# A change to a kernel

A Trainium2 kernel in Tile. Each change is traced through the code before it is run; then its result is given, and at the end why.

## The inputs

From the reference program:

~~~python
D_MODEL = 1024
BATCH = 1
SEQ = 1024
DEPTH = 1
DEC_BATCH = 8
DEC_SEQ = 8
PAST_LEN = 8192
PAGE_SIZE = 128
SGU_WIDTH = D_MODEL
SGU_GROUPS = 4
SGU_CHUNK = 128
MLSTM_WIDTH = D_MODEL
MLSTM_HEADS = 4
MLSTM_DK = MLSTM_WIDTH // MLSTM_HEADS
MLSTM_DV = MLSTM_WIDTH // MLSTM_HEADS
MLSTM_CHUNK = 128
POOL_WIDTH = D_MODEL
POOL_WINDOWS = (2, 4, 8, 16)
POOL_GROUPS = 4
POOL_BUF = 15
N_BRANCH = 3
EPS = 1e-6
IN_SIZES = (N_BRANCH * D_MODEL, SGU_WIDTH, SGU_WIDTH, SGU_WIDTH,
            MLSTM_WIDTH, MLSTM_WIDTH, MLSTM_WIDTH, MLSTM_WIDTH, MLSTM_WIDTH,
            MLSTM_HEADS, MLSTM_HEADS, POOL_WIDTH, POOL_WIDTH)
N_IN = sum(IN_SIZES)
kernel_name = "gated_sgu_mlstm_pool_decoder_step"
_first_inputs = setup_inputs
_narrow_inputs = setup_inputs
~~~

The reference program's inputs, by name, type and shape:

~~~text
x_prompt: float32 [1, 1024, 1024]
x_sample: float32 [8, 8, 1024]
c_prompt: float32 [1, 1024]
c_sample: float32 [8, 1024]
state_mlstm_C: float32 [1, 8, 4, 256, 256]
state_mlstm_n: float32 [1, 8, 4, 256]
state_mlstm_m: float32 [1, 8, 4]
state_pool: float32 [1, 8, 15, 1024]
w_mod: float32 [1, 1024, 3072]
b_mod: float32 [1, 3072]
norm_g: float32 [1, 1024]
w_in: float32 [1, 1024, 13320]
b_if: float32 [1, 8]
sgu_ln_g: float32 [1, 1024]
sgu_ln_b: float32 [1, 1024]
w_sgu: float32 [1, 4, 128, 128]
b_sgu: float32 [1, 4, 128]
mlstm_norm_g: float32 [1, 1024]
w_pool: float32 [1, 4, 256, 256]
pool_scale: float32 [1, 1024]
w_br_a: float32 [1, 1024, 1024]
w_br_b: float32 [1, 1024, 1024]
w_br_c: float32 [1, 1024, 1024]
w_out: float32 [1, 1024, 1024]
final_norm_g: float32 [1024]
~~~

## The kernel

This version passes the check below. Parts that the changes do not touch are left out, as marked.

~~~python
import numpy as np
import concourse.bacc as bacc
import concourse.bass as bass
import concourse.tile as tile
from concourse import mybir
from concourse.bass_utils import run_bass_kernel_spmd
F32 = mybir.dt.float32
F32R = mybir.dt.float32r
AF = mybir.ActivationFunctionType
ALU = mybir.AluOpType
PSUM = bass.MemoryType.PSUM
DRAM = bass.MemoryType.DRAM
D = 1024
TP = 1024
NB = 8
TS = 64
T = TP + TS
NH = 4
KT = 8
EPS = 1e-6
NEG = -1e30
GROUPS = ((0, 364), (364, 362), (726, 362))
WINDOWS = (2, 4, 8, 16)
PB = 15
SW = 1088
# ... lines 26 to 82 stand in the diff
        self.nc = tc.nc
        self.i = ins
        self.o = outs
        self.V = tc.nc.vector
        self.A = tc.nc.scalar
        self.G = tc.nc.gpsimd
# ... lines 89 to 94 stand in the diff
        return f"{s}_{self.uid}"
    def slot(self, shape, dt=F32, name="s"):
        n = int(np.prod(shape[1:]))
        assert n <= SW, shape
        t = self.slots.tile([128, SW], dt, tag="s", name=self.nm(name))
        v = t[: shape[0], :n]
        if len(shape) == 3:
            v = v.rearrange("p (a b) -> p a b", b=shape[2])
        elif len(shape) == 4:
            v = v.rearrange("p (a b c) -> p a b c", b=shape[2], c=shape[3])
        return v
    def ps(self):
        return self.psum.tile([128, 512], F32, tag="ps", name=self.nm("ps"))
    def const(self, shape, name, dt=F32):
        return self.consts.tile(shape, dt, name=name)
    def cload(self, key, shape=None, src=None):
        src = self.i[key] if src is None else src
        t = self.const(list(shape or src.shape), "c_" + key)
        self.S.dma_start(t, src)
        return t
    def split(self, src, hi, lo):
        self.A.copy(hi, src)
        self.V.tensor_tensor(out=lo, in0=src, in1=hi.bitcast(F32), op=ALU.subtract)
# ... lines 118 to 122 left out
        self.G.tensor_tensor(out=y, in0=x, in1=self.mhalf[:p, :n], op=ALU.pow)
    def rsqrt_end(self, y, x, t):
        self.V.scalar_tensor_tensor(out=t, in0=y, scalar=-0.5, in1=x, op0=ALU.mult, op1=ALU.mult)
        self.V.tensor_tensor(out=t, in0=t, in1=y, op=ALU.mult)
        self.V.scalar_tensor_tensor(out=y, in0=t, scalar=1.5, in1=y, op0=ALU.add, op1=ALU.mult)
    def tick(self, n=1):
        for _ in range(n):
            while self.side:
                try:
                    next(self.side[0])
                    break
                except StopIteration:
                    self.side.pop(0)
            else:
                return
    def drain(self):
        while self.side:
            self.tick()
    def prep_some(self, panel, u, total):
        want = -(-NQ * (u + 2) // max(1, total - 1))
# ... lines 143 to 161 stand in the diff
            for k in range(nk):
                if hook is not None:
                    hook(k)
# ... lines 165 to 170 stand in the diff
        for u, (f, g) in enumerate(units):
            p = self.ps()
            for k in range(nk):
# ... lines 174 to 213 stand in the diff
                self.body()
    def dtile(self, shape, name):
        return self.dram.tile(shape, F32, name=name)
    def body(self):
# ... lines 218 to 236 stand in the diff
            for n in range(4):
                pan["br", x, n] = st.add(i["w_br"][x * 4 + n])
        for n in range(4):
            pan["out", n] = st.add(i["w_out"][n])
        self.pan = pan
        self.qd = self.dtile([8, 128, T], "qd")
        self.kd = self.dtile([8, 128, T], "kd")
# ... lines 244 to 261 stand in the diff
        bview = lambda ap: ap.rearrange("p (b j) -> p b j", j=8)
# ... lines 263 to 267 left out
        raws, wsp, pmod, xs, xsp = {}, {}, {}, {}, {}
        panels = (4, 5, 6, 7, 0, 1, 2, 3)
        def mod_load():
# ... lines 271 to 273 left out
            for j in range(0, KT, m):
                S.dma_start(raws[n][j // 4][:, j % 4 : j % 4 + m], i["w_mod"][panels[n]][:, j : j + m, :])
        def x_load():
# ... lines 277 to 283 stand in the diff
        ng = self.cload("norm_gT")
# ... lines 285 to 298 left out
        A.activation(sc, cT, AF.Tanh, scale=0.5)
        V.scalar_tensor_tensor(out=sc, in0=sc, scalar=1.0, in1=cT, op0=ALU.add, op1=ALU.mult)
        V.tensor_scalar(sc, sc, 0.5, None, ALU.mult)
        A.copy(self.scs[:, :, 0:9], sc)
        V.tensor_tensor(out=self.scs[:, :, 32:41], in0=sc, in1=self.scs[:, :, 0:9].bitcast(F32), op=ALU.subtract)
# ... lines 304 to 307 left out
        w0, w1 = self.pan["q", 0], self.pan["q", 1]
        sums, rows, turned, sw, rb = [], [], [], [], []
# ... lines 310 to 331 left out
            t = self.tmp.tile([64, PW], F32, tag="smp", name=self.nm("smp"), bufs=2)
# ... lines 333 to 376 left out
        def mms(part):
            n = nxt(part)
            w, k = (w0, w1)[n // KT], n % KT
            if part == "high" and k == 0:
                sums.append([self.ps() for _ in range(6)])
            ah, al = xsp[k]
            for u in range(6):
# ... lines 384 to 393 stand in the diff
                m = 128 if t < 8 else 64
                PE.matmul(p[:m, t : t + 1], acc[0][:, t * 128 : t * 128 + m], ones, start=True, stop=True)
# ... lines 396 to 402 left out
        def rms_rows():
            rb.append(self.slot([128, T], name="rb"))
            for b in range(3):
# ... lines 406 to 412 left out
                A.copy(rb[0][:, b * 512 : b * 512 + n], p[:, :n])
        def h_scale(eng):
            x = xs[nxt("hs")]
# ... lines 416 to 423 stand in the diff
            hl = self.slot([128, T], F32R, name="hlo")
            A.activation(hh[:, :TP], x[:, :TP], AF.Identity, bias=sm[:, k, 0:1])
            A.copy(hh[:, smp], x[:, smp])
# ... lines 427 to 435 stand in the diff
            A.copy(self.scs2[:, :, 0:9], sm)
            V.tensor_tensor(out=self.scs2[:, :, 32:41], in0=sm, in1=self.scs2[:, :, 0:9].bitcast(F32), op=ALU.subtract)
        def shift_mm():
# ... lines 439 to 447 stand in the diff
        def shift_turn():
            t = turned.pop(0)
# ... lines 450 to 464 left out
        def finish_rows(n):
            for f in range(2):
                G.tensor_tensor(out=rows[n][f], in0=rows[n][f], in1=rb[0], op=ALU.mult)
            yield
            for f in range(2):
                r = rows[n][f]
                A.activation(r[:, :TP], r[:, :TP], AF.Identity, bias=sw[n][:, f, 0:1])
                V.tensor_tensor(out=bview(r[:, smp]), in0=bview(r[:, smp]), in1=bcol(sw[n][:, f, 1:9]), op=ALU.add)
                G.dma_start(self.qd[2 * n + f], r)
                yield
            rows[n] = None
            if n:
                self.scs2 = None
                rb.clear()
# ... lines 479 to 488 left out
        self.st.ahead = 1
# ... lines 490 to 497 stand in the diff
            g0, w = GROUPS[g]
            if g == 0:
                st[f] = self.slot([128, T], name="row")
            if scale is None:
                self.A.copy(st[f][:, g0 : g0 + w], ps)
            else:
                self.A.mul(st[f][:, g0 : g0 + w], ps, scale)
            if g == 2:
                self.G.dma_start(dst[2 * n + f], st.pop(f))
        return evac
    def gen_gate(self):
        i, V, S, PE = self.i, self.V, self.S, self.PE
        row = self.slot([9, D], name="gate")
        bm = self.slot([9, D], name="bgate")
        S.dma_start(bm, i["bmodg"].partition_broadcast(9))
        def load(n):
            if n == 4:
                return None
            w = []
            for j in range(2):
                raw = self.slot([128, 4, 256], name="wg")
                S.dma_start(raw, i["w_mod"][8 + n][:, j * 4 : j * 4 + 4, :])
                w.append([raw, None, None])
            return w
# ... lines 522 to 544 left out
    def inputs_of_mixers(self):
        i, V, A, G, S = self.i, self.V, self.A, self.G, self.S
# ... lines 547 to 560 left out
        self.n0 = self.cload("state_nT")
        self.ngc = self.cload("mnorm_gT")
# ... lines 563 to 570 stand in the diff
        V.tensor_scalar(self.bsgu, self.bsgu, 0.5, None, ALU.mult)
        V.tensor_scalar(self.ngc, self.ngc, 0.5, None, ALU.mult)
        V.tensor_scalar(self.psc, self.psc, 0.5, None, ALU.mult)
        self.drain()
        self.va = [self.slot([128, D], name="va") for _ in range(9)]
        for n in range(4):
            def evac(t, src, n=n):
                m = src.shape[0]
                A.activation(self.va[t][:m, n * 256 : n * 256 + 256], src, AF.Gelu_apprx_tanh)
            self.a_panel(self.pan["va", n], self.h, self.hs, evac)
# ... lines 581 to 588 stand in the diff
            if n == 0:
                self.side += [self.gen_gates(), self.gen_gate()]
        for n in range(4):
            self.a_panel(self.pan["ob", n], self.h, self.hs, self.evac_tok(n, self.od, "tanh"))
        self.hs = None
        self.drain()
    def evac_tok(self, n, dst, kind):
        V, A = self.V, self.A
        st = {}
        def evac(t, src):
            m = src.shape[0]
            if t % 4 == 0:
                st[0] = self.slot([128, 4, 256], name="tok")
            out = st[0][:m, t % 4, :]
            v = src[:, :256]
            if kind == "copy":
                if m == 64:
                    V.tensor_copy(out, v)
                else:
                    A.copy(out, v)
            else:
                A.activation(out, v, AF.Tanh, scale=0.5)
            if src.shape[1] > 256:
                A.copy(self.gsb[:m, t, :], src[:, 256:264])
            cs = slice(n * 256, n * 256 + 256)
            if t == 8:
                self.G.dma_start(dst[TP:T, cs], out)
            elif t % 4 == 3:
                r0 = (t - 3) * 128
                self.G.dma_start(dst[r0 : r0 + 512, cs].rearrange("(c p) f -> p c f", p=128), st[0])
        return evac
    def gen_ln(self):
        i, V, G, S = self.i, self.V, self.G, self.S
# ... lines 622 to 649 left out
    def gen_sgu(self):
        V, G, PE = self.V, self.G, self.PE
        for f in range(8):
# ... lines 653 to 658 stand in the diff
                    for j in range(4):
                        PE.matmul(p[:, j * 128 : j * 128 + 128], self.va[b * 4 + j][:, fs], self.w_sguT[:, g, :],
# ... lines 661 to 665 left out
                else:
                    PE.matmul(p[:, :64], self.va[8][:64, fs], self.w_sguS[:, g, :], start=True, stop=True)
                    V.scalar_tensor_tensor(
# ... lines 669 to 675 stand in the diff
        i, V, A, G, PE, S = self.i, self.V, self.A, self.G, self.PE, self.S
        row = lambda nm_: self.slot([NH, T], name=nm_)
# ... lines 678 to 681 left out
        for which, dst in ((0, ir), (1, fr)):
# ... lines 683 to 691 left out
        ab = row("ab")
        V.scalar_tensor_tensor(out=ab, in0=fr, scalar=-1.0, in1=fr, op0=ALU.mult, op1=ALU.max)
        A.activation(ab, ab, AF.Exp, scale=-1.0)
        yield
        A.activation(ab, ab, AF.Ln, bias=1.0)
        V.scalar_tensor_tensor(out=fr, in0=fr, scalar=0.0, in1=ab, op0=ALU.min, op1=ALU.subtract)
# ... lines 698 to 701 left out
        V.tensor_tensor(out=ir, in0=ir, in1=b, op=ALU.subtract)
# ... lines 703 to 718 left out
        def view(r, p):
            o, c, l, j = p
            return r[:, o : o + c * l].rearrange("p (c l) -> p c l", l=l)
# ... lines 722 to 730 left out
        V.tensor_tensor(out=dec, in0=mc[:, :16], in1=me, op=ALU.subtract)
        A.activation(dec, dec, AF.Exp)
        G.dma_start(self.decd, dec)
        V.tensor_tensor(out=mns, in0=me[:, 8:16], in1=b[:, TP + 7 : T : 8], op=ALU.add)
        G.dma_start(self.o["m_s"], mns)
        yield
        wi = ng
# ... lines 738 to 742 left out
        V.tensor_tensor(out=b, in0=b, in1=m, op=ALU.add)
        A.activation(b, b, AF.Exp, scale=-1.0)
# ... lines 745 to 755 left out
        self.cols = self.const([128, 3, 9, NH], "cols")
# ... lines 757 to 769 left out
        S.dma_start(self.decb, self.decd.partition_broadcast(128))
# ... lines 771 to 776 stand in the diff
            w = WINDOWS[g]
            wp = self.slot([128, 2, 256], name="wp")
            S.dma_start(wp, i["w_pool"][g])
            wsl = self.slot([128, 2, 2, 256], F32R, name="wpsplit")
            self.split(wp, wsl[:, 0], wsl[:, 1])
            pbs, pss = {}, {}
            def evac_p(f, gr, ps, g=g, pbs=pbs, pss=pss):
# ... lines 784 to 790 stand in the diff
                    G.tensor_copy(pss[f][:, :, 0:PB], sp)
                np_ = min(n, TP - g0)
                A.copy(pbs[f][:, 16 + g0 : 16 + g0 + np_], ps[:, :np_])
# ... lines 794 to 802 stand in the diff
                    bufs = [self.slot([128, 16 + TP], name="pa") for _ in range(2 if w > 2 else 1)]
                    sbufs = [self.tmp.tile([128, 8, 23], F32, tag="psa", name=self.nm("psa"), bufs=2) for _ in bufs]
# ... lines 805 to 827 left out
                    hi = self.slot([128, T], F32R, name="phi")
                    lo = self.slot([128, T], F32R, name="plo")
                    self.split(po, hi, lo)
# ... lines 831 to 836 stand in the diff
                        fs = slice(f * 128, f * 128 + 128)
                        for k in range(2):
                            ah, al = pooled[k]
# ... lines 840 to 848 left out
                if g == 3:
# ... lines 850 to 900 stand in the diff
                g0, w = GROUPS[g]
                if g == 0:
                    st[f] = self.slot([128, T], name="mg")
                A.activation(st[f][:, g0 : g0 + w], ps, AF.Tanh, scale=0.5)
                if g == 2:
                    G.dma_start(self.mgd[2 * n + f], st.pop(f))
            if n < 11:
# ... lines 908 to 913 stand in the diff
                self.h = None
# ... lines 915 to 927 left out
        raw = self.slot([128, T], name="yraw")
# ... lines 929 to 942 left out
        def hook(k):
            if k > 0:
                self.prep_load(x)
                if k > 1:
                    self.prep_split(x)
        return hook
    def lstm_tail(self, c, m, t1, st6, den):
        V, G = self.V, self.G
# ... lines 951 to 955 left out
        V.tensor_tensor(out=r, in0=den[:m], in1=self.cols[:m, 1, c, :], op=ALU.max)
        V.reciprocal(r, r)
        V.tensor_tensor(out=v, in0=r, in1=r, op=ALU.mult)
        V.tensor_tensor(out=v, in0=v, in1=mv[:m, :, 1], op=ALU.mult)
        V.tensor_scalar(v, v, EPS, None, ALU.add)
        self.rsqrt(rs, v, rt)
        V.tensor_tensor(out=rs, in0=rs, in1=r, op=ALU.mult)
# ... lines 963 to 966 left out
    def lstm_out(self, m, t1, t0):
        V, G, PE = self.V, self.G, self.PE
# ... lines 969 to 984 left out
    def gen_prompt(self):
        V, A, G, PE, S = self.V, self.A, self.G, self.PE, self.S
# ... lines 987 to 1114 left out
        i, V, A, G, PE, S = self.i, self.V, self.A, self.G, self.PE, self.S
# ... lines 1116 to 1125 left out
        V.tensor_tensor(out=rb[:m, 0], in0=rb[:m, 0], in1=self.masks.unsqueeze(1).to_broadcast([m, NH, m]), op=ALU.add)
# ... lines 1127 to 1137 left out
        V.tensor_tensor(out=E[:, 1], in0=p[:m, : NH * m].rearrange("p (h t) -> p h t", t=m), in1=E[:, 0], op=ALU.mult)
# ... lines 1139 to 1146 left out
        kh = self.slot([64, NH, 256], F32R, name="kh")
# ... lines 1148 to 1182 left out
        def load(n):
            if n >= 16:
                return
            h, b2 = divmod(n, 4)
            Ct = pair[n] = self.slot([128, 2, 2, 258], name="C0")
            for b in range(2):
                S.dma_start(Ct[:, b, :, 0:256], i["state_C"][2 * b2 + b, h].rearrange("(d p) e -> p d e", p=128))
            G.tensor_copy(Ct[:, :, :, 256], self.n0[:, h, 2 * b2 : 2 * b2 + 2, :])
            G.memset(Ct[:, :, :, 257:258], 0.0)
# ... lines 1192 to 1211 left out
            u = self.tmp.tile([64, PW], F32, tag="smp", name=self.nm("smp"), bufs=2)
# ... lines 1213 to 1252 left out
        t2 = self.slot([64, NH, 256], name="t2")
# ... lines 1254 to 1262 left out
    def finish(self):
        i, V, A, G, S = self.i, self.V, self.A, self.G, self.S
# ... lines 1265 to 1268 left out
        for xi, x in enumerate((2, 0, 1)):
            for n in range(4):
# ... lines 1271 to 1299 left out
                else:
                    y = (2, 0, 1)[xi + 1]
                    self.drain()
# ... lines 1303 to 1313 left out
        gs = self.slot([64, D], name="gs")
# ... lines 1315 to 1345 left out
        for n in range(4):
            cs = slice(n * 256, n * 256 + 256)
            def evac(t, src, n=n, cs=cs):
                m = src.shape[0]
                gt = gp if t < 8 else gs
                x = xo[t][:m, cs]
# ... lines 1352 to 1361 stand in the diff
                        final(order[order.index(t) - 1], 1)
                    final(t, 0)
                G.tensor_tensor(out=x, in0=x, in1=fg[:m, cs], op=ALU.mult)
            self.a_panel(self.pan["out", n], acts, mstack, evac, order=order if n == 3 else range(9))
        final(order[-1], 1)
_BLOCKS = (("mg", 0, 12), ("u", 3072, 4), ("va", 4096, 4), ("za", 5120, 4), ("q", 6144, 4), ("k", 7168, 4),
# ... lines 1368 to 1370 left out
for _name, _c0, _cnt in _BLOCKS:
# ... lines 1372 to 1377 stand in the diff
)
Builder.PLAN_1 = (
    "rW13SeSM1CPP3MS3PCfRTSgMCgPWSvRgTMgCRTvRTPzmWRmsmgPmPWmWgPRRmtms3R3WmW3tr"
)
def _layout(x):
    a = {k: np.asarray(v) for k, v in x.items()}
    f = np.float32
    L = {}
# ... lines 1386 to 1401 left out
    L["bmodg"] = bm[2048:]
    feat = lambda v: v.reshape(8, 128).T
# ... lines 1404 to 1409 stand in the diff
    L["w_out"] = panels(a["w_out"][0])
# ... lines 1411 to 1445 left out
_OUTS = {"y": (T, D), "C_p": (NH, 256, 256), "n_p": (128, NH, 2), "m_p": (NH, 1), "pool_p": (128, 8, PB),
         "C_s": (NB, NH, 256, 256), "n_s": (128, NH, 8, 2), "m_s": (NH, 8), "pool_s": (128, 8, 8, PB),
# ... lines 1448 to 1454 stand in the diff
        ins[k] = nc.dram_tensor(f"in_{k}_dram", v.shape, mybir.dt.from_np(v.dtype), kind="ExternalInput").ap()
    for n, (k, s) in enumerate(_OUTS.items()):
# ... lines 1457 to 1474 left out
~~~

## The check

Each version is built for the chip and then run in the instruction-level simulator with its race detector on. The run must end, and the outputs must be finite and agree with the reference within bounds. A version can fail by a data race, a semaphore race, a deadlock, NaN or inf, wrong values, a read of memory that it has not written, or a refusal by the build. The simulator fills memory that was never written with NaN and refuses most reads of bytes that still belong to an earlier tile. Tile gives a tile its slot at its first write; tiles of one tag take their slots in the order in which the code first writes them, while other ready work may be reordered; a deadlock over slots is found when the kernel is built.

## Change 1, to the kernel above

~~~diff
--- before.py
+++ after.py
@@ -26,57 +26,108 @@
 QK = 2
 NQ = KT // QK
 PW = 264
+HT = 272
 class Stream:
+    RAW = 7
+    UNITS = 8
     def __init__(self, kb):
         self.kb = kb
         self.queue = []
         self.loads = []
+        self.steps = []
         self.nload = 0
         self.nprep = 0
+        self.live = 0
+        self.units = 0
         self.ahead = 3
-    def add(self, src, cols=256):
-        p = dict(src=src, cols=cols, hi=None, lo=None, done=0)
+        self.defer = False
+        self.pending = None
+    def add(self, src, cols=256, seven=False):
+        p = dict(src=src, cols=cols, seven=seven, u=[], raw={}, x=None)
         self.queue.append(p)
-        for q in range(NQ):
-            self.loads.append([p, q, None])
+        n = len(self.loads)
+        for q in range(4):
+            self.loads.append((p, q))
+        for j in range(7 if seven else 4):
+            self.steps.append((p, j, n + ((1, 3, 3, 4, 4, 4, 4)[j] if seven else j + 1)))
         return p
+    def raw(self, name):
+        self.live += 1
+        return self.kb.wraw.tile([128, 528], F32, tag="raw", name=self.kb.nm(name))
     def load(self):
         if self.nload >= len(self.loads):
             return
-        ent = self.loads[self.nload]
-        p, q, _ = ent
-        t = self.kb.wraw.tile([128, QK, PW], F32, tag="raw", name=f"raw{self.nload}")
-        self.kb.nc.sync.dma_start(t[:, :, : p["cols"]], p["src"][:, q * QK : (q + 1) * QK, :])
-        ent[2] = t
+        p, q = self.loads[self.nload]
+        t = p["raw"][q] = self.raw("raw")
+        if p["seven"]:
+            kh, f = ((0, 0), (0, 1), (1, 1), (1, 0))[q]
+            self.kb.nc.sync.dma_start(t[:, :512], p["src"][kh, f])
+        else:
+            c = p["cols"]
+            self.kb.nc.sync.dma_start(t[:, : 2 * c].rearrange("p (k c) -> p k c", c=c), p["src"][:, q * 2 : q * 2 + 2, :])
         self.nload += 1
-    def step(self, between=None):
-        if self.nprep >= len(self.loads):
+    def fetch(self, want):
+        while self.nload < min(want, len(self.loads)):
+            if self.live >= self.RAW - 1 and self.nload >= self.steps[self.nprep][2]:
+                p, j, _ = self.steps[self.nprep]
+                if self.live >= self.RAW or (p["seven"] and p["x"] is None):
+                    return
+            self.load()
+    def flush(self):
+        if self.pending is not None:
+            lo, src, hi = self.pending
+            self.pending = None
+            self.kb.V.tensor_tensor(out=lo, in0=src, in1=hi.bitcast(F32), op=ALU.subtract)
+    def step(self):
+        if self.nprep >= len(self.steps):
             return
-        while self.nload < min(self.nprep + self.ahead, len(self.loads)):
-            self.load()
-        p, q, t = self.loads[self.nprep]
+        self.flush()
         kb = self.kb
-        n = p["cols"]
-        if p["hi"] is None:
-            p["hi"] = kb.wsp.tile([128, KT, PW], F32R, tag="whi", name=f"whi{self.nprep}")
-            p["lo"] = kb.wsp.tile([128, KT, PW], F32R, tag="wlo", name=f"wlo{self.nprep}")
-        sl = slice(q * QK, (q + 1) * QK)
-        hi = p["hi"][:, sl, :n]
-        kb.A.copy(hi, t[:, :, :n])
-        if between is not None:
-            between()
-        kb.V.tensor_tensor(out=p["lo"][:, sl, :n], in0=t[:, :, :n], in1=hi.bitcast(F32), op=ALU.subtract)
-        p["done"] += 1
-        self.loads[self.nprep][2] = None
+        p, j, need = self.steps[self.nprep]
+        self.fetch(need + self.ahead - 1)
+        raw = p["raw"]
+        n = 512 if p["seven"] else 2 * p["cols"]
+        V = kb.V
+        if p["seven"]:
+            b = lambda q: raw[q][:, :512]
+            if j == 1:
+                p["x"] = self.raw("sum")
+            x = None if p["x"] is None else p["x"][:, :512]
+            if j == 1:
+                V.tensor_tensor(out=x, in0=b(1), in1=b(2), op=ALU.add)
+            elif j == 2:
+                V.tensor_tensor(out=x, in0=x, in1=b(0), op=ALU.subtract)
+            elif j == 4:
+                V.tensor_tensor(out=b(1), in0=b(0), in1=b(1), op=ALU.subtract)
+            elif j == 6:
+                V.tensor_tensor(out=x, in0=b(3), in1=x, op=ALU.subtract)
+            src = x if j in (1, 2, 6) else b((0, 0, 0, 3, 1, 2)[j])
+            self.live -= (0, 0, 0, 0, 2, 1, 2)[j]
+        else:
+            src = raw[j][:, :n]
+            self.live -= 1
+        hi, lo = (kb.wsp.tile([128, 528], F32R, tag="u", name=kb.nm(x))[:, :n] for x in ("whi", "wlo"))
+        kb.A.copy(hi, src)
+        self.units += 1
+        p["u"].append((hi, lo))
+        self.pending = (lo, src, hi)
+        if not self.defer:
+            self.flush()
         self.nprep += 1
-        while self.nload < min(self.nprep + self.ahead, len(self.loads)):
-            self.load()
-    def need(self, p):
-        while p["done"] < NQ:
+        if self.nprep < len(self.steps):
+            self.fetch(self.steps[self.nprep][2] + self.ahead - 1)
+    def need(self, p, n=None):
+        n = (7 if p["seven"] else 4) if n is None else n
+        while len(p["u"]) < n:
             self.step()
-    def ahead_of(self, p):
-        i = self.queue.index(p) + 1
-        return i < len(self.queue) and self.queue[i]["done"] < NQ
+        if self.pending is not None and any(self.pending[0] is u[1] for u in p["u"][:n]):
+            self.flush()
+    def part(self, p, which, k, cols):
+        c = p["cols"]
+        o = (k % 2) * c
+        return p["u"][k // 2][which][:, o + cols.start : o + cols.stop]
+    def used(self, p):
+        self.units -= len(p["u"])
 class Builder:
     def __init__(self, tc, ins, outs):
         self.tc = tc
@@ -89,6 +140,7 @@
         self.PE = tc.nc.tensor
         self.S = tc.nc.sync
         self.side = []
+        self.pace = 1
         self.uid = 0
     def nm(self, s):
         self.uid += 1
@@ -143,19 +195,19 @@
         nxt = self.st.queue.index(panel) + 1
         if nxt < len(self.st.queue):
             p = self.st.queue[nxt]
-            while p["done"] < min(NQ, want):
+            while len(p["u"]) < min(NQ, want) and self.st.units < self.st.UNITS:
                 self.st.step()
     def b_panel(self, panel, acts, evac, nk=KT, kouter=False, hook=None):
         self.st.need(panel)
-        hi, lo = panel["hi"], panel["lo"]
+        part = self.st.part
         units = [(f, g) for f in range(2) for g in range(3)]
         def mms(ps, f, g, k):
             g0, n = GROUPS[g]
             ah, al = acts[k]
             fs = slice(f * 128, f * 128 + 128)
-            trip = ((hi, ah), (hi, al), (lo, ah))
+            trip = ((0, ah), (0, al), (1, ah))
             for j, (w, a) in enumerate(trip):
-                self.PE.matmul(ps[:, :n], w[:, k, fs], a[:, g0 : g0 + n],
+                self.PE.matmul(ps[:, :n], part(panel, w, k, fs), a[:, g0 : g0 + n],
                                start=(k == 0 and j == 0), stop=(k == nk - 1 and j == 2))
         if kouter:
             pss = [self.ps() for _ in units]
@@ -165,6 +217,7 @@
                 for (f, g), p in zip(units, pss):
                     mms(p, f, g, k)
                 self.prep_some(panel, k, nk)
+            self.st.used(panel)
             for (f, g), p in zip(units, pss):
                 evac(f, g, p[:, : GROUPS[g][1]])
             return
@@ -174,40 +227,102 @@
                 mms(p, f, g, k)
             evac(f, g, p[:, : GROUPS[g][1]])
             self.prep_some(panel, u, len(units))
-            self.tick()
+            self.tick(self.pace)
+        self.st.used(panel)
     def a_panel(self, panel, acts, stack, evac, cols=256, order=range(9)):
         self.st.need(panel)
-        hi, lo = panel["hi"], panel["lo"]
+        part = self.st.part
+        cs = slice(0, cols)
         for u, t in enumerate(order):
             p = self.ps()
             if t < 8:
                 ts = slice(t * 128, t * 128 + 128)
                 for k in range(KT):
                     ah, al = acts[k]
-                    for j, (a, w) in enumerate(((ah, hi), (ah, lo), (al, hi))):
-                        self.PE.matmul(p[:, :cols], a[:, ts], w[:, k, :cols],
+                    for j, (a, w) in enumerate(((ah, 0), (ah, 1), (al, 0))):
+                        self.PE.matmul(p[:, :cols], a[:, ts], part(panel, w, k, cs),
                                        start=(k == 0 and j == 0), stop=(k == KT - 1 and j == 2))
                 evac(t, p[:, :cols])
             else:
                 for k in range(KT):
-                    for j, w in enumerate((hi, lo)):
-                        self.PE.matmul(p[:, :cols], stack[:, k, :], w[:, k, :cols],
+                    for j in range(2):
+                        self.PE.matmul(p[:, :cols], stack[:, k, :], part(panel, j, k, cs),
                                        start=(k == 0 and j == 0), stop=(k == KT - 1 and j == 1))
                 r = self.tmp.tile([64, PW], F32, tag="smp", name=self.nm("smp"), bufs=2)
                 self.A.copy(r[:, :cols], p[64:128, :cols])
                 self.V.tensor_tensor(out=r[:, :cols], in0=r[:, :cols], in1=p[0:64, :cols], op=ALU.add)
                 evac(t, r[:, :cols])
             self.prep_some(panel, u, 9)
-            self.tick()
+            self.tick(self.pace)
+        self.st.used(panel)
+    ORDER = (1, 5, 6, 2, 7, 4, 3)
+    def seven(self, panel, B, evac, scale=None):
+        V, A, PE, st = self.V, self.A, self.PE, self.st
+        view = lambda t: t.rearrange("p (g n) -> p g n", g=2)
+        b1 = self.pairs.tile([128, 2, 512], F32, tag="b1", name=self.nm("b1"))
+        b5 = self.pairs.tile([128, 2, 512], F32, tag="b5", name=self.nm("b5"))
+        b2 = self.b2
+        cut = lambda b: b[:, :, :HT]
+        x12 = self.tmp.tile([128, 2 * HT], F32, tag="tt", name=self.nm("x12"), bufs=4)
+        x22 = self.tmp.tile([128, 2 * HT], F32, tag="tt", name=self.nm("x22"), bufs=4)
+        def copy(d, x):
+            if scale is None:
+                A.copy(d, x)
+            else:
+                A.mul(d, x, scale)
+        def add(x, b):
+            if scale is None:
+                V.tensor_tensor(out=x, in0=x, in1=b, op=ALU.add)
+            else:
+                V.scalar_tensor_tensor(out=x, in0=b, scalar=scale, in1=x, op0=ALU.mult, op1=ALU.add)
+        for i, n in enumerate(self.ORDER):
+            st.need(panel, i + 1)
+            wh, wl = panel["u"][i]
+            bank, new = {1: (b1, True), 5: (b5, True), 6: (b2, False), 2: (b1, False), 7: (b2, False), 4: (b2, False),
+                         3: (b5, False)}[n]
+            for g in range(2):
+                gs = slice(g * HT, g * HT + HT)
+                if self.fresh and n == 1:
+                    PE.matmul(b2[:, g, :HT], wh[:, 0:128], B[1][0][0][:, gs], start=True, stop=True)
+                for j in range(4):
+                    bh, bl = B[n][j]
+                    ks = slice(j * 128, j * 128 + 128)
+                    for m, (w, b) in enumerate(((wh, bh), (wh, bl), (wl, bh))):
+                        PE.matmul(bank[:, g, :HT], w[:, ks], b[:, gs], start=(new and j == 0 and m == 0),
+                                  stop=(j == 3 and m == 2), skip_group_check=True)
+                if n == 7:
+                    copy(view(x22)[:, g, :], b2[:, g, :HT])
+            st.units -= 1
+            if n == 1:
+                self.fresh = False
+                A.copy(cut(b2), cut(b1))
+            elif n == 6:
+                copy(view(x12), cut(b2))
+            elif n == 2:
+                evac(0, 0, cut(b1))
+            elif n == 7:
+                add(view(x22), cut(b5))
+                evac(1, 1, view(x22))
+            elif n == 4:
+                evac(1, 0, cut(b2))
+            elif n == 3:
+                add(view(x12), cut(b5))
+                evac(0, 1, view(x12))
+            for _ in range(2):
+                if st.units < st.UNITS and self.ahead(panel, i) < 6:
+                    st.step()
+            self.tick(self.pace)
+    def ahead(self, panel, i):
+        q = self.st.queue.index(panel)
+        return len(panel["u"]) - i - 1 + (len(self.st.queue[q + 1]["u"]) if q + 1 < len(self.st.queue) else 0)
     def build(self):
         tc = self.tc
         with (
             tc.tile_pool(name="consts", bufs=1) as self.consts,
-            tc.tile_pool(name="wraw", bufs=5) as self.wraw,
-            tc.tile_pool(name="wsp", bufs=2) as self.wsp,
+            tc.tile_pool(name="wraw", bufs=Stream.RAW) as self.wraw,
+            tc.tile_pool(name="wsp", bufs=2 * Stream.UNITS) as self.wsp,
             tc.tile_pool(name="tmp", bufs=3) as self.tmp,
             tc.tile_pool(name="slots", bufs=34) as self.slots,
-            tc.tile_pool(name="psum", bufs=8, space=PSUM) as self.psum,
             tc.tile_pool(name="dram", bufs=1, space=DRAM) as self.dram,
         ):
             with tc.manual_schedule():
@@ -218,19 +333,15 @@
         i = self.i
         self.st = st = Stream(self)
         pan = {}
-        for nm_ in ("q", "va", "k", "v", "ob"):
+        for n in range(4):
+            pan["q", n] = st.add(i["w_in"][self.PANEL["q"] + n])
+        for nm_, n in self.SEVEN:
+            pan[nm_, n] = st.add(i["w_in7"][self.PANEL7[nm_] + n], seven=True)
+        for nm_ in ("va", "v", "ob", "p"):
             for n in range(4):
                 g = nm_ == "v" and n == 0
                 src = i["w_v0"] if g else i["w_in"][self.PANEL[nm_] + n]
                 pan[nm_, n] = st.add(src, 264 if g else 256)
-        for n in range(4):
-            for nm_ in ("p", "zc"):
-                pan[nm_, n] = st.add(i["w_in"][self.PANEL[nm_] + n])
-        for n in range(4):
-            pan["zb", n] = st.add(i["w_in"][self.PANEL["zb"] + n])
-        for n in range(4):
-            for nm_ in ("u", "za"):
-                pan[nm_, n] = st.add(i["w_in"][self.PANEL[nm_] + n])
         for n in range(12):
             pan["mg", n] = st.add(i["w_in"][self.PANEL["mg"] + n])
         for x in (2, 0, 1):
@@ -244,18 +355,25 @@
         self.vd = self.dtile([T, D], "vd")
         self.od = self.dtile([T, D], "od")
         self.zd = [self.dtile([128, T], f"zd{f}") for f in range(8)]
-        self.sd = [self.dtile([128, T], f"sd{f}") for f in range(8)]
+        self.uzd = [self.dtile([128, T], f"uzd{f}") for f in range(8)]
+        self.zcd = [self.dtile([128, T], f"zcd{f}") for f in range(8)]
+        self.b12d = self.dtile([4, 2, 128, 2 * HT], "b12d")
         self.yd = {x: [self.dtile([128, T], f"yd{x}_{f}") for f in range(8)] for x in (0, 2)}
         self.ybd = self.dtile([8, 128, T], "ybd")
         self.mgd = [self.dtile([128, T], f"mgd{f}") for f in range(24)]
         self.rowd = self.dtile([2, NH, T], "rowd")
         self.decd = self.dtile([NH, 16], "decd")
         self.gated = self.dtile([9, D], "gated")
-        self.start()
-        self.inputs_of_mixers()
-        self.pool_branch()
-        self.merge_gates()
-        self.finish()
+        tc = self.tc
+        with tc.tile_pool(name="psumA", bufs=8, space=PSUM) as self.psum:
+            self.start()
+        with tc.tile_pool(name="pairs", bufs=1, space=PSUM) as self.pairs:
+            self.seven_panels()
+        with tc.tile_pool(name="psumB", bufs=8, space=PSUM) as self.psum:
+            self.inputs_of_mixers()
+            self.pool_branch()
+            self.merge_gates()
+            self.finish()
     def start(self):
         i, V, A, G, PE, S = self.i, self.V, self.A, self.G, self.PE, self.S
         smp = slice(TP, T)
@@ -277,7 +395,8 @@
             k = nxt("xl")
             xs[k] = self.slot([128, T], name="x")
             S.dma_start(xs[k], i["xT"][k])
-        cT = self.cload("cT")
+        cT = self.slot([128, KT, 9], name="cT")
+        S.dma_start(cT, i["cT"])
         mod_load()
         sel = self.cload("sel")
         bmod = self.cload("bmodT")
@@ -384,10 +503,12 @@
                 f, (g0, m) = u // 3, GROUPS[u % 3]
                 fs = slice(f * 128, f * 128 + 128)
                 for j, (ww, a) in enumerate(((1, al),) if part == "low" else ((1, ah), (0, ah))):
-                    PE.matmul(sums[-1][u][:, :m], w["hi" if ww else "lo"][:, k, fs], a[:, g0 : g0 + m],
+                    PE.matmul(sums[-1][u][:, :m], self.st.part(w, 1 - ww, k, fs), a[:, g0 : g0 + m],
                               start=(k == 0 and part == "high" and j == 0), stop=(k == KT - 1 and part == "low"))
             if n >= KT and part == "low":
                 xsp[k] = None
+            if n == KT - 1 and part == "low":
+                self.st.units -= 4
         def rms_sum():
             p = self.ps()
             for t in range(9):
@@ -416,8 +537,6 @@
             eng.tensor_tensor(out=x, in0=x, in1=rb[0], op=ALU.mult)
         def h_make():
             k = nxt("hm")
-            if k == 0:
-                self.hs = self.slot([128, KT, 128], F32R, name="hstack")
             x = xs.pop(k)
             V.tensor_tensor(out=bview(x[:, smp]), in0=bview(x[:, smp]), in1=bcol(sm[:, k, 1:9]), op=ALU.add)
             hh = self.slot([128, T], F32R, name="hhi")
@@ -427,9 +546,10 @@
             V.scalar_tensor_tensor(out=hl[:, :TP], in0=x[:, :TP], scalar=sm[:, k, 0:1], in1=hh[:, :TP].bitcast(F32),
                                    op0=ALU.add, op1=ALU.subtract)
             V.tensor_tensor(out=hl[:, smp], in0=x[:, smp], in1=hh[:, smp].bitcast(F32), op=ALU.subtract)
-            A.copy(self.hs[:, k, 0:64], hh[:, smp].bitcast(F32))
-            G.tensor_copy(self.hs[:, k, 64:128], hl[:, smp].bitcast(F32))
             self.h.append((hh, hl))
+            if k < 4:
+                for j, t in enumerate((hh, hl)):
+                    G.dma_start(self.b12d[k, j], t[:, 2 * HT :].bitcast(F32))
         def shift_split():
             self.scs2 = self.slot([128, KT, 64], F32R, name="scs2")
             V.tensor_copy(self.scs2, zero.unsqueeze(1).to_broadcast([128, KT, 64]))
@@ -439,9 +559,9 @@
             w = (w0, w1)[nxt("sh")]
             p = self.ps()
             for k in range(KT):
-                for j in ("hi", "lo"):
-                    PE.matmul(p[:64, :256], self.scs2[:, k, :], w[j][:, k, :256],
-                              start=(k == 0 and j == "hi"), stop=(k == KT - 1 and j == "lo"))
+                for j in range(2):
+                    PE.matmul(p[:64, :256], self.scs2[:, k, :], self.st.part(w, j, k, slice(0, 256)),
+                              start=(k == 0 and j == 0), stop=(k == KT - 1 and j == 1))
             t = self.tmp.tile([64, PW], F32, tag="smp", name=self.nm("smp"), bufs=2)
             A.copy(t[:, :256], p[:64, :256])
             turned.append(t)
@@ -490,8 +610,109 @@
         for what in (self.PLAN_0 + self.PLAN_1).replace(" ", ""):
             ops[what]()
         self.st.ahead = 3
-        self.side = [finish_rows(0), finish_rows(1)]
+        self.st.used(w1)
+        self.st.defer = True
+        self.side = [finish_rows(0), finish_rows(1), self.gen_factors(0), self.gen_factors(1)]
+        self.B = {n: [None] * 4 for n in range(1, 8)}
+        self.t2 = {}
+        self.t4 = {}
+        self.pace = 2
         self.b_panel(self.pan["q", 2], self.h, self.evac_rows(2, self.qd))
+        self.drain()
+        def hook(k):
+            for j in range(2):
+                if k == j + 1:
+                    self.put_t4(j)
+            if k in (1, 3):
+                self.side = [self.gen_factors(2 + k // 2)]
+            self.tick(2)
+            if k in (5, 6):
+                self.put_t4(k - 3)
+        self.b_panel(self.pan["q", 3], self.h, self.evac_rows(3, self.qd), kouter=True, hook=hook)
+        self.drain()
+        self.pace = 1
+    def gen_factors(self, j):
+        V, A = self.V, self.A
+        W = 2 * HT
+        ab = []
+        for k in (j, j + 4):
+            hh, hl = self.h[k]
+            t = self.slot([128, T], name="fac")
+            V.tensor_tensor(out=t, in0=hh.bitcast(F32), in1=hl.bitcast(F32), op=ALU.add)
+            ab.append(t)
+            yield
+        a, b = ab
+        a0, a1, b0, b1 = a[:, :W], a[:, W:], b[:, :W], b[:, W:]
+        V.tensor_tensor(out=a0, in0=a1, in1=a0, op=ALU.subtract)
+        V.tensor_tensor(out=a1, in0=b1, in1=a1, op=ALU.subtract)
+        V.tensor_tensor(out=b1, in0=b1, in1=a0, op=ALU.subtract)
+        V.tensor_tensor(out=b0, in0=b0, in1=b1, op=ALU.subtract)
+        yield
+        t13 = [self.slot([128, T], F32R, name="t13") for _ in range(2)]
+        self.split(a, *t13)
+        if j % 2 == 0:
+            self.t2[j // 2] = [self.slot([128, T], F32R, name="t2") for _ in range(2)]
+        half = slice((j % 2) * W, (j % 2) * W + W)
+        t2 = [t[:, half] for t in self.t2[j // 2]]
+        self.split(b1, *t2)
+        self.t4[j] = b0
+        lo, up = slice(0, W), slice(W, T)
+        both = lambda t, s: tuple(x[:, s] for x in t)
+        self.B[1][j] = both(self.h[j], lo)
+        self.B[2][j] = both(self.h[j + 4], lo)
+        self.B[3][j] = both(self.h[j + 4], up)
+        self.B[4][j] = both(self.h[j], up)
+        self.B[5][j] = both(t13, lo)
+        self.B[6][j] = tuple(t2)
+        self.B[7][j] = both(t13, up)
+        yield
+    def put_t4(self, j):
+        self.split(self.t4.pop(j), *self.B[4][j])
+    def seven_panels(self):
+        V, A, G, S = self.V, self.A, self.G, self.S
+        W = 2 * HT
+        view = lambda t: t.rearrange("p (g n) -> p g n", g=2)
+        self.b2 = self.pairs.tile([128, 2, 512], F32, tag="b2", name="b2")
+        self.fresh = True
+        for nm_, n in self.SEVEN:
+            if nm_ != "za":
+                rows = {}
+            def row(f, t, rows=rows):
+                if f not in rows:
+                    rows[f] = [self.slot([128, T], name="row"), 0]
+                rows[f][1] += 1
+                return view(rows[f][0][:, t * W : t * W + W])
+            def done(dst, f, n=n, rows=rows):
+                if rows[f][1] % 2 == 0:
+                    G.dma_start(dst[2 * n + f], rows[f][0])
+            def evac(f, t, src, nm_=nm_):
+                d = row(f, t)
+                if nm_ == "k":
+                    if (f, t) in ((0, 1), (1, 1)):
+                        V.tensor_copy(d, src)
+                    else:
+                        A.mul(d, src, 0.0625)
+                    done(self.kd, f)
+                elif nm_ == "u":
+                    A.activation(d, src, AF.Gelu_apprx_tanh)
+                else:
+                    x = self.tmp.tile([128, W], F32, tag="tt", name=self.nm("ev"), bufs=4)
+                    x = view(x) if nm_ == "za" else d
+                    A.activation(x, src, AF.Tanh, scale=0.5)
+                    V.scalar_tensor_tensor(out=x, in0=x, scalar=1.0, in1=src, op0=ALU.add, op1=ALU.mult)
+                    if nm_ == "za":
+                        V.tensor_tensor(out=d, in0=d, in1=x, op=ALU.mult)
+                    done({"zb": self.zd, "zc": self.zcd, "za": self.uzd}[nm_], f)
+            self.seven(self.pan[nm_, n], self.B, evac, 0.0625 if nm_ == "k" else None)
+        for j in range(4):
+            for m in range(2):
+                S.dma_start(self.h[j][m][:, W:].bitcast(F32), self.b12d[j, m])
+        self.hs = self.slot([128, KT, 128], F32R, name="hstack")
+        for k in (4, 5, 6, 7, 0, 1, 2, 3):
+            hh, hl = self.h[k]
+            A.copy(self.hs[:, k, 0:64], hh[:, TP:T].bitcast(F32))
+            G.tensor_copy(self.hs[:, k, 64:128], hl[:, TP:T].bitcast(F32))
+        self.B = self.b2 = None
     def evac_rows(self, n, dst, scale=None):
         st = {}
         def evac(f, g, ps):
@@ -563,8 +784,6 @@
         self.psc = self.cload("pool_scaleT")
         self.invc = self.const([128, NH, 16], "invc")
         S.dma_start(self.invc, i["invcnt"].partition_broadcast(128))
-        for n in range(3, 4):
-            self.b_panel(self.pan["q", n], self.h, self.evac_rows(n, self.qd))
         for g in range(NH):
             V.tensor_tensor(out=self.w_sguT[:, g, :], in0=self.w_sguT[:, g, :], in1=cm, op=ALU.mult)
             V.tensor_tensor(out=self.w_sguS[:, g, :], in0=self.w_sguS[:, g, :], in1=cms, op=ALU.mult)
@@ -581,8 +800,6 @@
         self.drain()
         self.side = [self.gen_ln(), self.gen_sgu()]
         self.gsb = self.const([128, 9, 8], "gsb")
-        for n in range(4):
-            self.b_panel(self.pan["k", n], self.h, self.evac_rows(n, self.kd, 0.0625))
         for n in range(4):
             self.a_panel(self.pan["v", n], self.h, self.hs, self.evac_tok(n, self.vd, "copy"),
                          cols=264 if n == 0 else 256)
@@ -653,6 +870,8 @@
             g = f // 2
             fs = slice(f * 128, f * 128 + 128)
             s = self.slot([128, T], name="s")
+            uz = self.slot([128, T], name="uz")
+            self.S.dma_start(uz, self.uzd[f])
             for b in range(3):
                 p = self.ps()
                 if b < 2:
@@ -669,7 +888,8 @@
                         out=s[:, TP:T].rearrange("p (c t) -> p c t", t=8),
                         in0=p[:, :64].rearrange("p (c t) -> p c t", t=8), scalar=0.5,
                         in1=self.bsgu[:, g, 0:8].unsqueeze(1).to_broadcast([128, 8, 8]), op0=ALU.mult, op1=ALU.add)
-                    G.dma_start(self.sd[f], s)
+                    V.tensor_tensor(out=s, in0=s, in1=uz, op=ALU.mult)
+                    G.dma_start(self.yd[0][f], s)
                 yield
         self.va = self.w_sguT = self.bsgu = None
     def gen_gates(self):
@@ -771,6 +991,7 @@
         yield
     def pool_branch(self):
         i, V, A, G, S = self.i, self.V, self.A, self.G, self.S
+        self.pace = 2
         npp = self.const([128, 8, PB], "npp")
         nps = self.slot([128, 8, 8, PB], name="nps")
         for g in range(4):
@@ -784,7 +1005,7 @@
                 g0, n = GROUPS[gr]
                 if gr == 0:
                     pbs[f] = self.slot([128, 16 + TP], name="pb")
-                    pss[f] = self.tmp.tile([128, 8, 23], F32, tag="psb", name=self.nm("psb"), bufs=2)
+                    pss[f] = self.tmp.tile([128, 8, 23], F32, tag="psb", name=self.nm("psb"), bufs=4)
                     sp = self.tmp.tile([128, 8, PB], F32, tag="spl", name=self.nm("spl"), bufs=2)
                     S.dma_start(sp, i["state_poolT"][2 * g + f])
                     G.memset(pbs[f][:, 0:16], 0.0)
@@ -794,9 +1015,9 @@
                 if np_ < n:
                     A.copy(pss[f][:, :, PB:23], ps[:, np_:n].rearrange("p (b j) -> p b j", j=8))
             self.b_panel(self.pan["p", g], self.h, evac_p)
-            gates = {}
-            def gen_pool(g=g, w=w, pbs=pbs, pss=pss, gates=gates, wsl=wsl):
+            def gen_pool(g=g, w=w, pbs=pbs, pss=pss, wsl=wsl):
                 pooled = {}
+                gates = {}
                 for f in range(2):
                     pb, sb = pbs[f], pss[f]
                     cur, cs = pb, sb
@@ -831,6 +1052,9 @@
                     pooled[f] = (hi, lo)
                     yield
                 for f in range(2):
+                    gates[f] = self.slot([128, T], name="zc")
+                    S.dma_start(gates[f], self.zcd[2 * g + f])
+                for f in range(2):
                     for gr in range(3):
                         g0, n = GROUPS[gr]
                         p = self.ps()
@@ -850,51 +1074,10 @@
                     G.dma_start(self.o["pool_p"], npp)
                     G.dma_start(self.o["pool_s"], nps)
             self.side.append(gen_pool())
-            def evac_z(f, gr, ps, g=g, gates=gates):
-                g0, n = GROUPS[gr]
-                if gr == 0:
-                    gates[f] = self.slot([128, T], name="zc")
-                z = gates[f][:, g0 : g0 + n]
-                A.activation(z, ps, AF.Tanh, scale=0.5)
-                V.scalar_tensor_tensor(out=z, in0=z, scalar=1.0, in1=ps, op0=ALU.add, op1=ALU.mult)
-            self.b_panel(self.pan["zc", g], self.h, evac_z)
     def merge_gates(self):
         V, A, G, S = self.V, self.A, self.G, self.S
         self.side += [self.gen_prompt(), self.gen_sample()]
-        for n in range(4):
-            st = {}
-            def evac_zb(f, g, ps, n=n, st=st):
-                g0, w = GROUPS[g]
-                if g == 0:
-                    st[f] = self.slot([128, T], name="zb")
-                z = st[f][:, g0 : g0 + w]
-                A.activation(z, ps, AF.Tanh, scale=0.5)
-                V.scalar_tensor_tensor(out=z, in0=z, scalar=1.0, in1=ps, op0=ALU.add, op1=ALU.mult)
-                if g == 2:
-                    G.dma_start(self.zd[2 * n + f], st.pop(f))
-            self.b_panel(self.pan["zb", n], self.h, evac_zb)
-        for n in range(4):
-            ss = [self.slot([128, T], name="sr") for _ in range(2)]
-            for f in range(2):
-                S.dma_start(ss[f], self.sd[2 * n + f])
-            def evac_u(f, g, ps):
-                g0, w = GROUPS[g]
-                t = self.tmp.tile([128, 364], F32, tag="tt", name=self.nm("ev"), bufs=4)
-                A.activation(t[:, :w], ps, AF.Gelu_apprx_tanh)
-                s = ss[f][:, g0 : g0 + w]
-                V.tensor_tensor(out=s, in0=s, in1=t[:, :w], op=ALU.mult)
-            def evac_za(f, g, ps, n=n):
-                g0, w = GROUPS[g]
-                t = self.tmp.tile([128, 364], F32, tag="tt", name=self.nm("ev"), bufs=4)
-                A.activation(t[:, :w], ps, AF.Tanh, scale=0.5)
-                V.scalar_tensor_tensor(out=t[:, :w], in0=t[:, :w], scalar=1.0, in1=ps, op0=ALU.add, op1=ALU.mult)
-                s = ss[f][:, g0 : g0 + w]
-                V.tensor_tensor(out=s, in0=s, in1=t[:, :w], op=ALU.mult)
-                if g == 2:
-                    G.dma_start(self.yd[0][2 * n + f], s0[f])
-            s0 = ss
-            self.b_panel(self.pan["u", n], self.h, evac_u)
-            self.b_panel(self.pan["za", n], self.h, evac_za)
+        self.pace = 3
         for n in range(12):
             st = {}
             def evac(f, g, ps, n=n):
@@ -908,6 +1091,8 @@
                 self.b_panel(self.pan["mg", n], self.h, evac)
             else:
                 self.acts = {}
+                self.drain()
+                self.pace = 1
                 for _ in self.prep_y(2):
                     pass
                 self.b_panel(self.pan["mg", n], self.h, evac, kouter=True, hook=self.prep_rest(2))
@@ -1352,10 +1537,10 @@
                 last = n == 3 and t == order[-1]
                 if last:
                     final(order[-2], 1)
-                tt = self.tmp.tile([128, 364], F32, tag="tt", name=self.nm("tt"), bufs=4)
+                tt = self.tmp.tile([128, 2 * HT], F32, tag="tt", name=self.nm("tt"), bufs=4)
                 V.tensor_tensor(out=tt[:m, :256], in0=gt[:m, cs], in1=src, op=ALU.mult)
                 V.tensor_tensor(out=x, in0=x, in1=tt[:m, :256], op=ALU.add)
-                t2 = self.tmp.tile([128, 364], F32, tag="tt", name=self.nm("tt"), bufs=4)
+                t2 = self.tmp.tile([128, 2 * HT], F32, tag="tt", name=self.nm("tt"), bufs=4)
                 A.activation(t2[:m, :256], x, AF.Square, accum_out=ssq[:m, t, n : n + 1])
                 if n == 3:
                     if t != order[0] and not last:
@@ -1372,6 +1557,9 @@
     _PANEL[_name] = _n
     _n += _cnt
 Builder.PANEL = _PANEL
+Builder.SEVEN = tuple((b, n) for b in ("k", "zb", "zc") for n in range(4)) + tuple(
+    (b, n) for n in range(4) for b in ("u", "za"))
+Builder.PANEL7 = {b: 4 * n for n, b in enumerate(("k", "zb", "zc", "u", "za"))}
 Builder.PLAN_0 = (
     "wSS3w21M2W2CT1QVwSH4SL2wPQMV2Q1CWTHR21VSPHLSPMQ3Q2RVHLRLCTPVWSRHL23SPWQQMC3RVTHAHLLwPRQV3H"
     "LPSSRPR1WS3"
@@ -1404,6 +1592,9 @@
     L["norm_gT"] = feat(a["norm_g"][0])
     wi = a["w_in"][0]
     L["w_in"] = panels(np.concatenate([wi[:, c0 : c0 + 256 * n] for _, c0, n in _BLOCKS], 1))
+    c0 = {b: c for b, c, _ in _BLOCKS}
+    w7 = np.concatenate([wi[:, c0[b] : c0[b] + 1024] for b in ("k", "zb", "zc", "u", "za")], 1)
+    L["w_in7"] = w7.reshape(2, 4, 128, 20, 2, 128).transpose(3, 0, 4, 2, 1, 5).reshape(20, 2, 2, 128, 512)
     v0 = np.concatenate([wi[:, 8192:8448], wi[:, 11264:11272]], 1)
     L["w_v0"] = v0.reshape(8, 128, 264).transpose(1, 0, 2)
     L["w_br"] = np.concatenate([panels(a[n][0]) for n in ("w_br_a", "w_br_b", "w_br_c")], 0)
@@ -1448,7 +1639,7 @@
          "sgu": (TS, D)}
 def kernel(**inputs):
     L = _layout(inputs)
-    nc = bacc.Bacc("TRN2", target_bir_lowering=False, num_devices=1)
+    nc = bacc.Bacc("TRN2", target_bir_lowering=False, num_devices=1, dynamic_dma_scratch_size=8192)
     arrays, ins, outs = {}, {}, {}
     for k, v in L.items():
         arrays[f"in_{k}_dram"] = v
~~~

### Trace

1. Hunks in order.
- Stream: one `raw` tag (7 × [128,528]) and one `u` tag (16 × [128,528]); counters `live` and `units`; a deferred `lo` subtract; seven-step panels.
- `b_panel`/`a_panel`: weights through `part`; `used`; `tick(self.pace)`.
- `seven`: banks b1, b5, b2, two each; `tt` tiles of 544 columns.
- `build`/`body`: PSUM pools psumA, pairs, psumB in turn; DRAM `uzd`, `zcd`, `b12d`; `sd` goes.
- `start`: `cT` becomes a slot, `hs` moves, the upper half of h[0..3] is saved.
- `gen_factors`, `put_t4`, `seven_panels` are new.
- k, zb, zc, u, za leave their old places; `gen_sgu` and `gen_pool` read DRAM.
- psb has 4 bufs, pace is 2 or 3, `w_in7` is new, DMA scratch is 8192.

2. Algebra of the seven products. Loads q=0..3 are `((0, 0), (0, 1), (1, 1), (1, 0))` as (kh,f), so b0=A11, b1=A21, b2=A22, b3=A12. Steps: A11; x=A21+A22=S1; x−A11=S2; A12; b1=A11−A21=S3; A22; x=A12−S2=S4. `ORDER = (1, 5, 6, 2, 7, 4, 3)` pairs these with P1, P5, P6, P2, P7, P4, P3.
Factors: a0=B12−B11=T1, a1=B22−B12=T3, b1=B22−T1=T2, b0=B21−T2=−T4. B[5] takes the lower and B[7] the upper half of t13.
Results: b1=P1+P2=C11; b2=P1+P6 (x12), then +P7 (x22), then plus the product with −T4, which is C21; x22+P5=C22; b5=P5+P3, with x12 C12. All four match Winograd's form. `w_in7` transposes to (panel,kh,f,p,j,m), the order that `w[:, ks]` reads.

3. PSUM bits. Product 6 adds onto data that `A.copy(cut(b2), cut(b1))` put in b2. The Trainium skill's PSUM page says ScalarE writes do not set written-bits, so are they set? In the first panel, `if self.fresh and n == 1` issues a start=True matmul over 272 columns of each b2 bank before the copy. That sets the bits, and nothing later starts a group in b2, so they last through all 20 panels. b1 starts at n=1 and adds at n=2; b5 starts at 5 and adds at 3. Each g has its own bank, so no start clears another open group. Each VectorE instruction here has at most one PSUM input.

4. Raw tiles, RAW=7, `ahead`=3. Could a load need an eighth slot while a deferred subtract still reads its source? Take panel base n. After j0: loads to n+5, live 5. At j1, x makes 6. After j2: want n+6, x exists, live 6, so one load, live 7; nothing has been discounted and seven tiles are truly held. After j3, want is still n+6. At j4 live drops by 2 while b1 is pending, but want stays n+6, no load. j5 is likewise. After j6: live 2, want n+7, one load; the pending x makes four real tiles. Ordinary panels keep three loaded plus one pending. No overcommit.

5. Is a pending `lo` read before it is written, or its source changed? `step` calls `flush` before touching x or b(1), and `need` flushes when `self.pending[0] is u[1]` for a unit about to be used. Both orders hold.

6. Units, 8 pairs in 16 buffers. `seven` steps only while `st.units < st.UNITS` and ahead < 6, and subtracts one after a unit's last matmul is emitted. At the last za panel va0 gives four units and up to a few of va1, under eight. For q panels: w0's four are subtracted after its low products although `shift_mm` reads w0 later. In PLAN strings `W` occurs eight times before the first `s` and four after it; if `W` is the step and `s` is `shift_mm` (the table is left out), q2's units come only after w0's last read. Whether an unseen caller still passes `between` cannot be read; the verdict does not rest on it.

7. Overwriting h[0..3]. `put_t4(0)` runs in hook(1), after q3's k=0 products; put_t4(1) at k=2, (2) at 5, (3) at 6. Each follows its own k. `gen_factors` has four yields: j=2 runs wholly in hooks 1 and 2, j=3 in hooks 3 and 4, so replacing `self.side` loses nothing and both h tiles are read before their overwrite. The saved half is `t[:, 2 * HT :]`, written to `b12d` in `h_make` and restored to `[:, W:]`; `hs` is built after the restore, so its sample columns 1024..1087 are the real h. The DMA goes through `.bitcast(F32)` on both ends, so no dtype cast on the sync queue.

8. Slots, 34. At k=3 of q3: h 16, t13 6+2, t2 4, one b, two fac: 31. In the seven panels: 16+8+4=28, `scs` 1, rows 2, at most 2 from the panel before: 33. In the va phase, with `scs` and the `sgc` tile: 16+1+9+2=28, then, among others, tok tiles, `lng`, `lnb`, s and uz. No excess appears. `tt`: x12, x22 and one or two `ev` tiles against four bufs; x12 is first written at n=6, x22 at n=7, each released in its own panel.

9. Row counting. For u, `rows[f][1]` reaches 2 with no `done`; za makes 3, then 4, and only then stores `uzd`. k, zb, zc store at 2. The `if nm_ != "za"` guard keeps u's dictionary for za. `gen_sgu` multiplies its half-scaled s by uz and stores `yd[0]`, the same product as before. k's scale 0.0625 is applied once: in `copy`/`add` for x12 and x22, in `A.mul` for C11 and C21.

10. Moved consumers. `zcd`, `zd`, `kd`, `uzd` are all written before inputs_of_mixers begins. Sides using `ps()` are not live while only `pairs` exists: q3 ends with `self.drain()`. psb with 4 bufs covers two pool groups. `merge_gates` drains before the outer-k panel takes six banks.

11. Space, bytes per partition: raw 14784 against 10560 (+4224); `u` 33792 against 33792; tt 8704 against 5888 (+2816); psb +1472; cT −288; scratch −8192, if 16 KiB was the default. Net about +32. The absolute total cannot be formed from the printed lines. PSUM needs 8, 6, 8 banks in turn. Whether 8 KiB of descriptor scratch suffices for the GpSimd DMAs is not shown.

12. Weighing. No printed line leads to a failure. The riskiest new access is ScalarE-seeded accumulation in b2, closed by the start=True matmul under `self.fresh`; next is overwriting h's upper half, closed by the hook order and the `b12d` restore. Left over are the space margin, the smaller scratch, the loss of precision through the sums, and unseen callers of `step`. The forecast is a pass.

Verdict before the run: it passes the check (chance of passing: 76 in 100).

### Result

The version passed the check. It also gave the right result on a Trainium2 chip.

## Why change 1 passed

A near version deadlocked:

~~~text
DeadlockException: Deadlock detected!
Tile psb_1293_10620 (needed by I-10624, InstTensorCopy from kernel.py::1011) is waiting for a slot of tag 'psb' of pool 'tmp' (bufs=4); all of that tag's slots are held by psb_1223_10138, psb_1246_10261, psb_1259_10367, psb_1282_10504.
If the tiles on a line above must be live at the same time, raise bufs= for their tag or give some of them another tag.
  line 1648, in kernel: with tile.TileContext(nc) as tc:
~~~

From that version to this one:

~~~diff
--- before.py
+++ after.py
@@ -992,4 +992,5 @@
     def pool_branch(self):
         i, V, A, G, S = self.i, self.V, self.A, self.G, self.S
+        self.pace = 2
         npp = self.const([128, 8, PB], "npp")
         nps = self.slot([128, 8, 8, PB], name="nps")
~~~

The weakest place is tag `psb`, `bufs=4`. Each pool group takes two of these tiles, and `gen_pool`, a side generator, is what releases them. The change deletes the `zc` panel, which gave six of each group's twelve ticks. `self.pace = 2` makes the remaining six-unit `p` panel give 6 × 2 = 12 again.

The kernel before the change passed with two bufs, so group g's tiles were free in time for group g+1: within 6 ticks of the append for f=0, 9 for f=1. Both versions start with an empty side list and give 12 ticks between appends, so the backlog is the same. Four bufs now need release only after 12 and 18 ticks.

At pace 1 a group gets six ticks, the deadlines return to 6 and 9, and a backlog can grow. The near run says so: the `InstTensorCopy` needing `psb_1293_10620` is `G.tensor_copy(pss[f][:, :, 0:PB], sp)`, with four older tiles held. The readers that would free a slot are issued by later ticks. The blocked group is likely the last, because group 0 meets the same deadlines as before; the message does not name it.

The rule, one slot per live tile of a tag, comes from the message. The near version produced no program.

The trace in hindsight. Step 12's pass held, resting on steps 2, 3 and 7: Winograd products, written-bits in b2, and the upper-half restore. Step 10 passed the real risk with "psb with 4 bufs covers two pool groups", a true capacity but no count of ticks, so the need for the doubled pace was never tested.

Step 8 is false in "At k=3 of q3: h 16, t13 6+2": the last t13 pair is created in hook 4, so k=3 holds, with `scs`, 16+6+4+1+2+1 = 30, and 32 comes at k=4. Both stay under 34.

Step 6 is false in "under eight". In the last `za` panel, `va0` holds its four units by i=4, and the two `step` calls at i=5 and again at i=6 give `va1` four more, so `st.units` reaches exactly eight, which the sixteen `u` buffers just hold. Step 6's plan reading leaned on a left-out table and was labelled so. The result settles step 11's doubts on space and scratch, and those on precision and on unseen callers of `step`.

To carry over. When a change removes a panel whose units also tick a side generator, count the ticks left between appends and compare them with the tick by which each tile that generator releases must be free; the buffer count alone does not settle it.
